# A change to a kernel

A Trainium2 kernel in raw Bass. Each change is traced through the code before it is run; then its result is given, and at the end why.

## The inputs

From the reference program:

~~~python
D_MODEL = 1024
BATCH = 1
SEQ = 128
DEPTH = 2
DEC_BATCH = 1
DEC_SEQ = 256
PAST_LEN = 128
F32 = jnp.float32
GRID_W = 64
BLOCK = 128
ROPE_BASE = 10000.0
NEG = -1e30
LN_EPS = 1e-5
RMS_EPS = 1e-6
HY_W = 256
HY_BANDS = 16
HY_EMB = 1 + 2 * HY_BANDS
HY_FFN = 64
HY_SIN_FREQ = 1.0
HY_FAST_DECAY = 0.3
HY_SLOW_DECAY = 1.5
HY_TARGET = 1e-2
WIN_HEADS = 4
WIN_KV_HEADS = 2
WIN_HD = 64
WINDOW = 128
RET_HEADS = 4
RET_DK = 64
RET_DV = 128
MLA_HEADS = 4
MLA_Q_LORA = 256
MLA_KV_LORA = 128
MLA_NOPE = 64
MLA_ROPE = 32
MLA_V = 64
N_EXPERTS = 16
N_GROUPS = 4
TOP_K = 2
D_EXPERT = 256
ROUTE_SCALE = 2.5
N_BRANCH = 4
ALPHA = (2.0 * DEPTH) ** 0.25
BETA = (8.0 * DEPTH) ** -0.25
COL_SIZES = (3 * HY_W,
             WIN_HEADS * WIN_HD, WIN_KV_HEADS * WIN_HD, WIN_KV_HEADS * WIN_HD,
             RET_HEADS * RET_DK, RET_HEADS * RET_DK, RET_HEADS * RET_DV, RET_HEADS * RET_DV,
             MLA_Q_LORA, MLA_KV_LORA, MLA_ROPE,
             N_BRANCH * D_MODEL)
~~~

The reference program's inputs, by name, type and shape:

~~~text
x_prompt: float32 [1, 128, 1024]
x_sample: float32 [1, 256, 1024]
cache_win_k: float32 [1, 2, 128, 2, 64]
cache_win_v: float32 [1, 2, 128, 2, 64]
cache_mla_ckv: float32 [1, 2, 128, 128]
cache_mla_krope: float32 [1, 2, 128, 32]
state_ret_fwd: float32 [1, 2, 4, 64, 128]
state_ret_bwd: float32 [1, 2, 4, 64, 128]
c: float32 [1, 1024]
c_ctx: float32 [1024]
w_ada: float32 [2, 1024, 6144]
b_ada: float32 [2, 6144]
w_in: float32 [2, 1024, 7328]
hy_conv_w: float32 [2, 3, 768]
hy_conv_b: float32 [2, 768]
hy_w1: float32 [2, 33, 64]
hy_b1: float32 [2, 64]
hy_w2: float32 [2, 64, 64]
hy_b2: float32 [2, 64]
hy_w3: float32 [2, 64, 1024]
hy_bias: float32 [2, 2, 256]
win_sink: float32 [2, 4]
ret_decay_fwd: float32 [2, 4]
ret_decay_bwd: float32 [2, 4]
mla_q_norm: float32 [2, 256]
mla_kv_norm: float32 [2, 128]
mla_w_uq: float32 [2, 256, 384]
mla_w_ukv: float32 [2, 128, 512]
w_br_a: float32 [2, 256, 1024]
w_br_b: float32 [2, 256, 1024]
w_br_c: float32 [2, 512, 1024]
w_br_d: float32 [2, 256, 1024]
w_out: float32 [2, 1024, 1024]
ln1_g: float32 [2, 1024]
ln1_b: float32 [2, 1024]
ln2_g: float32 [2, 1024]
ln2_b: float32 [2, 1024]
router_w: float32 [1024, 16]
router_b: float32 [16]
moe_w_gate: float32 [2, 16, 1024, 256]
moe_w_up: float32 [2, 16, 1024, 256]
moe_w_down: float32 [2, 16, 256, 1024]
~~~

## The kernel

This version passes the check below. Parts that the changes do not touch are left out, as marked.

~~~python
import math
from contextlib import ExitStack
import numpy as np
# ... lines 4 to 9 stand in the diff
AX = mybir.AxisListType
P = 128
D = 1024
DT = D // P
DEPTH = 2
LP, LS = 128, 256
TOK = LP + LS
NT = TOK // P
# ... lines 18 to 23 left out
WIN_HD = 64
# ... lines 25 to 27 left out
N_EXPERTS, N_GROUPS, D_EXPERT = 16, 4, 256
EPG = N_EXPERTS // N_GROUPS
# ... lines 30 to 33 left out
TWO_PI_A = 6.28125
TWO_PI_B = 2.0 * math.pi - TWO_PI_A
# ... lines 36 to 47 stand in the diff
        return f"a{n // ADA_UNITS}" if n % ADA_UNITS == ADA_UNITS - 1 else None
    if unit.startswith("out"):
# ... lines 50 to 62 left out
def ada(n):
    return (f"a{n}", [f"ada{ADA_UNITS * n + i}" for i in range(ADA_UNITS)], [f"a{n}"])
# ... lines 65 to 71 stand in the diff
         ("fil2", [], ["fil2"]),
# ... lines 73 to 125 left out
    s += [("g1", [], [f"g1{c}{h}" for c in range(2) for h in range(2)]),
          ("out", [f"out{k}" for k in range(DT)], [f"out{t}{h}" for t in range(NT) for h in range(2)]),
# ... lines 128 to 133 stand in the diff
JOBS = [j for _, _, js in stages() for j in js]
UNIT_AT = {u: i for i, u in enumerate(UNITS)}
UNITS_BEFORE = [len(UNITS[s::SLOTS]) for s in range(SLOTS)]
UNITS_LAYER = [n + N_EXPERTS for n in UNITS_BEFORE]
MOE_SLOT = [(len(UNITS) + j) % SLOTS for j in range(SLOTS)]
IN_UNITS = ([f"hy{i}" for i in range(6)] + ["rk0", "rk1", "rq0", "rq1"] + [f"rv{i}" for i in range(4)]
            + [f"rg{i}" for i in range(4)] + ["wq0", "wq1", "wk", "wv", "cq0", "cq1", "ck", "krope"]
            + [f"g{d}{b}" for d in range(DT) for b in range(4)])
# ... lines 142 to 147 stand in the diff
PARTS = [("conv_w", 18), ("conv_b", 6), ("hy_bias", 4), ("hy_b1", 1), ("hy_b2", 1), ("hy_w1", HY_FFN),
# ... lines 149 to 156 left out
N_PARAM = _at
# ... lines 158 to 164 stand in the diff
    CONST_AT[_n] = (_at, _w)
    _at += _w
N_CONST = _at
def shape_constants():
# ... lines 169 to 213 left out
    cb, sb = rope(WIN_HD)
    c["cos_b"], c["sin_b"] = np.tile(cb, (2, 1)), np.tile(sb, (2, 1))
    cd, sd = rope(ROPE)
    for n, a in (("cos_d", cd), ("sin_d", sd)):
        m = np.zeros((P, LS))
# ... lines 219 to 223 left out
    c["l_minus_i"] = np.broadcast_to(LS - np.arange(LS) * 1.0, (P, LS))
# ... lines 225 to 231 stand in the diff
            np.ascontiguousarray(decay.astype(np.float32)))
def build(nc, x_in, cond, units_ada, units_in, units_br, units_out, units_moe, params, hy_w3, ln_rows, router_w,
          router_b, consts, dist, hy_decay, y_prompt, y_sample, new_k, new_v, new_ckv, new_krope, new_rf, new_rb):
    comb_dram = nc.dram_tensor("combine_rows", [N_EXPERTS, TOK], F32, kind="Internal").ap()
    with ExitStack() as ctx:
        def sb(name, shape):
            return ctx.enter_context(nc.sbuf_tensor(name, shape, F32))
        def raw_sem(name):
            return ctx.enter_context(nc.semaphore(name))
        psum = ctx.enter_context(nc.psum_tensor("psum", [P, BANKS, 512], F32))
        ring = sb("ring", [P, SLOTS, DT, P])
# ... lines 243 to 257 stand in the diff
        rg = sb("rg", [P, NT, 512])
        rqd = sb("rqd", [P, 2, 2, LS])
        kd = sb("kd", [P, 2, HEADS, 64])
        st_out = sb("st_out", [64, 2, HEADS * DV])
        qB = sb("qB", [P, 2, TOK])
        kB = sb("kB", [P, TOK])
        vB = sb("vB", [P, NT, P])
        rt_tmp = sb("rt_tmp", [P, 3, LS])
# ... lines 266 to 277 stand in the diff
            if len(shape) == 2:
                return v.rearrange("p (a b) -> p a b", a=shape[0])
            if len(shape) == 3:
                return v.rearrange("p (a b c) -> p a b c", a=shape[0], b=shape[1])
            return v
# ... lines 283 to 285 left out
        def const(name):
            a, w = CONST_AT[name]
            return cst[:, a:a + w]
# ... lines 289 to 304 left out
        cb = region(R1, 5120, 2, TOK)
        hid = region(R1, 5888, 2, TOK)
        sg = region(R1, 6656, 2, TOK)
# ... lines 308 to 319 left out
        S = region(RE, 0, HEADS, TOK)
# ... lines 321 to 329 left out
        comb = region(R1, 7680, NT, N_EXPERTS)
        combT = region(R1, 7680 + 64, TOK)
        scores = region(R1, 7680 + 512, NT * N_GROUPS, EPG)
        kout = region(R1, 9216, P)
        fc = region(RE, TOK, TOK)
        sqj = region(RE, 2048, 256)
        upd = region(RE, 0, 2, 512)
# ... lines 337 to 342 stand in the diff
        filled = [raw_sem(f"bank_filled{b}") for b in range(BANKS)]
        drained = [raw_sem(f"bank_drained{b}") for b in range(BANKS)]
        zeros = ctx.enter_context(nc.sbuf_tensor("zeros", [P, 512], BF16))
        per_layer = {}
        def sem(name, increments):
            s = raw_sem(name)
            per_layer[name] = increments
            return s
        def nth(l, s, k):
            return l * per_layer[s.name] + k
        ada_used = sem("ada_used", ADA_BLOCKS * (ADA_UNITS - 1))
# ... lines 354 to 359 stand in the diff
        cond_ready = raw_sem("cond_ready")
# ... lines 361 to 370 left out
        hT_even, hT_odd = sem("hT_even", 8), sem("hT_odd", 8)
# ... lines 372 to 404 left out
        yb_ready, yd_ready = sem("yb_ready", 3), sem("yd_ready", 3)
# ... lines 406 to 411 stand in the diff
        comb_stored = sem("comb_stored", 16)
        cb_ready = [sem(f"cb_ready{i}", 8 * 16) for i in range(2)]
        silu_ready = sem("silu_ready", 32)
        hid_ready = sem("hid_ready", 32)
        x2_ready = sem("x2_ready", 1)
        outs_stored = sem("outs_stored", 6 * 16)
        def settle(eng):
            eng.sem_inc(settled, 1)
        def bank(job):
            return JOB_AT[job] % BANKS
        def filling(l, job):
            return l * JOBS_LAYER[bank(job)] + JOB_AT[job] // BANKS + 2
        def draining(l, job):
            return l * JOBS_LAYER[bank(job)] + JOB_AT[job] // BANKS + 1
# ... lines 426 to 432 left out
        def _(sp):
            sp.dma_start(cst[:], consts).then_inc(cst_ready, 16)
            sp.dma_start(rw[:], router_w).then_inc(cst_ready, 16)
            sp.dma_start(rb[:], router_b).then_inc(cst_ready, 16)
            sp.dma_start(condS[:], cond).then_inc(cst_ready, 16)
            sp.dma_start(X[:], x_in).then_inc(cst_ready, 16)
# ... lines 439 to 448 left out
            def wait_read(sp, l, u):
                if (job := reader(u)) is not None:
                    sp.wait_ge(filled[bank(job)], filling(l, job))
                    psum[:, bank(job), :]
                elif u.startswith("ada"):
                    n = int(u[3:])
                    sp.wait_ge(ada_used, nth(l, ada_used, (ADA_UNITS - 1) * (n // ADA_UNITS) + n % ADA_UNITS + 1))
                else:
                    sp.wait_ge(out_used, nth(l, out_used, int(u[3:]) + 1))
            with sp.Fori(0, DEPTH) as l:
                for i, u in enumerate(UNITS):
                    s = i % SLOTS
# ... lines 461 to 472 stand in the diff
                        sp.dma_start(prm[:], params[l]).then_inc(prm_ready, 16)
                for j, s in enumerate(MOE_SLOT):
                    wait_read(sp, l, UNITS[len(UNITS) - SLOTS + j])
# ... lines 476 to 486 stand in the diff
            sp.dma_start(y_sample, X[:, 1:NT, :]).then_inc(y_stored, 16)
            sp.wait_ge(y_stored, 32)
            sp.wait_ge(outs_stored, DEPTH * 6 * 16)
        @block.tensor
        def _(pe):
# ... lines 492 to 498 stand in the diff
            pe.wait_ge(zeros_ready, 1)
            layer = ExitStack()
            l = layer.enter_context(pe.Fori(0, DEPTH))
            mm = nc.tensor.matmul
            def project(u, job):
                pe.wait_ge(slot_loaded[slot_of(u)], loading(l, u))
                w = ring[:, slot_of(u), :, :]
                pe.wait_ge(drained[bank(job)], draining(l, job))
# ... lines 507 to 510 left out
            def project_rows(us, job):
                s = UNIT_AT[us[0]] % SLOTS
                for u in us:
                    pe.wait_ge(slot_loaded[slot_of(u)], loading(l, u))
                    ring[:, slot_of(u), :, :]
                for t in range(NT):
                    pe.wait_ge(drained[bank(f"{job}{t}")], draining(l, f"{job}{t}"))
# ... lines 518 to 522 left out
            def turn_rows(job, parts):
                pe.wait_ge(drained[bank(job)], draining(l, job))
                o = psum[:, bank(job), :]
                at = 0
                for a in parts:
                    n, m = a.shape[0], a.shape[1]
                    i = nc.tensor.transpose(o[0:m, at:at + n], a, ident[0:n, 0:n])
                    at += n
                i.then_inc(filled[bank(job)], 1)
            def do_gate(d, b):
                project(f"g{d}{b}", f"gate{d}{b}")
            def dft(order):
                pe.wait_ge(vtok_ready, nth(l, vtok_ready, 3 * order + 3))
                for f in range(FT):
                    pe.wait_ge(drained[bank(f"U{order}{f}")], draining(l, f"U{order}{f}"))
# ... lines 538 to 546 left out
            def idft(order, name):
                pe.wait_ge(Yc_ready, nth(l, Yc_ready, order + 1))
                pe.wait_ge(Ys_ready, nth(l, Ys_ready, order + 1))
                for ct in range(2):
                    pe.wait_ge(drained[bank(f"{name}{ct}")], draining(l, f"{name}{ct}"))
# ... lines 552 to 559 left out
            def modulation(us, job):
                pe.wait_ge(drained[bank(job)], draining(l, job))
                o = psum[:, bank(job), :]
                for n, u in enumerate(us):
# ... lines 564 to 574 stand in the diff
                        i.then_inc(ada_used, 1)
            def modulation_columns(n):
                pe.wait_ge(mod_rows_ready, nth(l, mod_rows_ready, n + 1))
                pe.wait_ge(drained[bank(f"m{n}")], draining(l, f"m{n}"))
                o = psum[:, bank(f"m{n}"), :]
                for j in range(ADA_UNITS):
                    i = mm(o[:, 2 * j:2 * j + 2], mod_rows[n][:, j * P:(j + 1) * P], const("row_sel"),
                           start=True, stop=True)
                i.then_inc(filled[bank(f"m{n}")], 1)
            def rows_of(job, col, ready):
                pe.wait_ge(mod_ready, nth(l, mod_ready, ready))
                for c in range(2):
                    for h in range(2):
                        pe.wait_ge(drained[bank(f"{job}{c}{h}")], draining(l, f"{job}{c}{h}"))
# ... lines 589 to 593 left out
            def attend_scores(n, t):
                for h in range(HEADS):
                    pe.wait_ge(drained[bank(f"s{n}{t}{h}")], draining(l, f"s{n}{t}{h}"))
# ... lines 597 to 614 left out
            def attend_out(n, t):
                pe.wait_ge(PT_ready, nth(l, PT_ready, (0 if n == "B" else 12) + 4 * t + 4))
                pe.wait_ge(drained[bank(f"o{n}{t}")], draining(l, f"o{n}{t}"))
# ... lines 618 to 634 left out
            for name, us, js in stages():
                if name == "fil1":
                    pe.wait_ge(prm_ready, nth(l, prm_ready, 16))
                    pe.wait_ge(drained[bank("fil1")], draining(l, "fil1"))
# ... lines 639 to 646 left out
                elif name == "fil2":
                    pe.wait_ge(sin_ready, nth(l, sin_ready, 1))
                    pe.wait_ge(drained[bank("fil2")], draining(l, "fil2"))
# ... lines 650 to 823 left out
                elif name == "rD":
                    pe.wait_ge(qD_ready, nth(l, qD_ready, 4))
                    for x in range(2):
                        pe.wait_ge(drained[bank(f"rD{x}")], draining(l, f"rD{x}"))
# ... lines 828 to 854 left out
                elif name.startswith("br"):
# ... lines 856 to 861 left out
                    pe.wait_ge(slot_loaded[slot_of(f"br{d}a")], loading(l, f"br{d}a"))
                    pe.wait_ge(slot_loaded[slot_of(f"br{d}b")], loading(l, f"br{d}b"))
# ... lines 864 to 867 left out
                    for b, n in enumerate((2, 2, 4, 2)):
                        pe.wait_ge(drained[bank(f"br{d}{b}")], draining(l, f"br{d}{b}"))
# ... lines 870 to 879 left out
                elif name == "out":
                    pe.wait_ge(merged_ready, nth(l, merged_ready, 8))
                    for j in js:
                        pe.wait_ge(drained[bank(j)], draining(l, j))
                        psum[:, bank(j), :]
                    for k in range(DT):
                        pe.wait_ge(slot_loaded[slot_of(f"out{k}")], loading(l, f"out{k}"))
                        w = ring[:, slot_of(f"out{k}"), :, :].rearrange("p a b -> p (a b)")
                        for n, (t, h) in enumerate((t, h) for t in range(NT) for h in range(2)):
                            i = mm(psum[:, bank(js[n]), :], merged[:, k, t * P:(t + 1) * P], w[:, h * 512:(h + 1) * 512],
                                   start=k == 0, stop=k == DT - 1, skip_group_check=True)
# ... lines 891 to 894 left out
                elif name == "rt":
                    pe.wait_ge(hT_even, nth(l, hT_even, 8))
# ... lines 897 to 935 stand in the diff
            layer.close()
        @block.gpsimd
        def _(pool):
            nc.gpsimd.memset(zeros[:], 0.0).then_inc(zeros_ready, 1)
            layer = ExitStack()
            l = layer.enter_context(pool.Fori(0, DEPTH))
# ... lines 942 to 987 left out
            pool.dma_start(comb_dram, combT[0:N_EXPERTS, :]).then_inc(comb_stored, 16)
            pool.wait_ge(comb_stored, nth(l, comb_stored, 16))
            settle(pool)
            for i in range(2):
                pool.dma_start(cb[:, i, :], comb_dram[i:i + 1, :].to_broadcast([P, TOK])).then_inc(cb_ready[i], 16)
            with pool.Fori(1, N_EXPERTS // 2) as it:
                for i in range(2):
                    pool.wait_ge(hid_ready, l * 32 + it * 4 + 2 * i - 2)
                    settle(pool)
                    pool.dma_start(cb[:, i, :], comb_rows[it, i].to_broadcast([P, TOK])).then_inc(cb_ready[i], 16)
            layer.close()
        @block.scalar
        def _(act):
            F = nc.scalar.activation
            act.wait_ge(cst_ready, 80)
            F(condS[:], condS[:], ACT.Silu).then_inc(cond_ready, 1)
# ... lines 1004 to 1028 left out
            def take_gate(d, b):
                if d >= 4:
                    act.wait_ge(merged_ready, nth(l, merged_ready, d - 3))
# ... lines 1032 to 1037 stand in the diff
            l = layer.enter_context(act.Fori(0, DEPTH))
            for name, us, js in stages():
                if name[0] == "a":
# ... lines 1041 to 1048 left out
                    F(mod_rows[n], psum[:, bank(name), :], ACT.Copy).then_inc(drained[bank(name)], 1)
                    act.drain().then_inc(mod_rows_ready, 1)
                elif name in ("hT", "h2T"):
                    act.wait_ge(mod_ready, nth(l, mod_ready, ADA_FIRST if name == "hT" else ADA_BLOCKS))
# ... lines 1053 to 1061 left out
                elif name in ("fil1", "fil2"):
# ... lines 1063 to 1083 left out
                    F(dkc[:, 1, :], lg[:, 4:8], ACT.Exp, scale=const("p_bwd")).then_inc(E_act, 1)
                elif name == "K":
                    for j in js:
                        f = int(j[2])
                        act.wait_ge(filled[bank(j)], filling(l, j))
                        F((Kc if j[1] == "c" else Ks)[:, f, :], psum[:, bank(j), :], ACT.Copy).then_inc(drained[bank(j)], 1)
                        act.drain().then_inc(K_ready, 1)
                elif name == "rk":
                    for j in range(2):
                        act.wait_ge(filled[bank(f"rk{j}")], filling(l, f"rk{j}"))
                        F(rk[:, j, :], psum[:, bank(f"rk{j}"), 0:TOK], ACT.Copy, scale=64.0 ** -0.5).then_inc(drained[bank(f"rk{j}")], 1)
                        act.drain().then_inc(rk_ready, 1)
                elif name == "rq":
                    for j in range(2):
                        act.wait_ge(filled[bank(f"rq{j}")], filling(l, f"rq{j}"))
                        F(rq[:, j, :], psum[:, bank(f"rq{j}"), 0:TOK], ACT.Copy).then_inc(drained[bank(f"rq{j}")], 1)
                        act.drain().then_inc(rq_ready, 1)
                elif name in ("rv0", "rv1"):
# ... lines 1102 to 1104 left out
                    for t in range(NT):
                        act.wait_ge(filled[bank(f"{name}{t}")], filling(l, f"{name}{t}"))
                        F(rv[:, t, c:c + 256], psum[:, bank(f"{name}{t}"), 0:256], ACT.Copy).then_inc(drained[bank(f"{name}{t}")], 1)
# ... lines 1108 to 1114 left out
                elif name in ("U0", "U1"):
                    for f in range(FT):
# ... lines 1117 to 1120 left out
                        F(U[:, f, :, :].rearrange("p a b -> p (a b)"), psum[:, bank(f"{name}{f}"), :], ACT.Copy).then_inc(drained[bank(f"{name}{f}")], 1)
                        act.drain().then_inc(U_ready, 1)
                elif name == "wq":
                    for j in range(2):
                        act.wait_ge(filled[bank(f"wq{j}")], filling(l, f"wq{j}"))
                        F(qB[:, j, :], psum[:, bank(f"wq{j}"), 0:TOK], ACT.Copy).then_inc(drained[bank(f"wq{j}")], 1)
                        act.drain().then_inc(qB_raw, 1)
                elif name == "wk":
                    act.wait_ge(filled[bank("wk")], filling(l, "wk"))
                    F(kB[:], psum[:, bank("wk"), 0:TOK], ACT.Copy).then_inc(drained[bank("wk")], 1)
                    act.drain().then_inc(kB_raw, 1)
                elif name == "wv":
                    act.wait_ge(filled[bank("wv")], filling(l, "wv"))
                    F(vB[:].rearrange("p a b -> p (a b)"), psum[:, bank("wv"), 0:TOK], ACT.Copy).then_inc(drained[bank("wv")], 1)
# ... lines 1135 to 1139 left out
                elif name == "rs":
                    for x in range(2):
                        act.wait_ge(filled[bank(js[x])], filling(l, js[x]))
                        F(st_out[:, x, :], psum[:, bank(js[x]), :][0:64, :], ACT.Copy).then_inc(drained[bank(js[x])], 1)
# ... lines 1144 to 1163 left out
                elif name[:2] in ("pB", "pD"):
                    n = P if name[2] == "0" else TOK
                    for h in (1, 3):
                        act.wait_ge(filled[bank(js[h])], filling(l, js[h]))
                        F(PT[:, h, 0:n], psum[:, bank(js[h]), :][:, 0:n], ACT.Copy).then_inc(drained[bank(js[h])], 1)
                        act.drain().then_inc(PT_ready, 1)
                elif name == "dT":
# ... lines 1171 to 1175 left out
                    F(ckvT, psum[:, bank("ckT"), 0:TOK], ACT.Copy).then_inc(drained[bank("ckT")], 1)
                    act.drain().then_inc(dT_ready, 1)
                elif name == "qD":
                    for h in range(HEADS):
                        act.wait_ge(filled[bank(js[h])], filling(l, js[h]))
                        F(qD[0:QK, h, :], psum[:, bank(js[h]), :][0:QK, 0:TOK], ACT.Copy).then_inc(drained[bank(js[h])], 1)
                        act.drain().then_inc(qD_ready, 1)
                elif name == "kD":
                    for h in range(HEADS):
                        act.wait_ge(filled[bank(js[h])], filling(l, js[h]))
                        F(kD[0:NOPE, h, :], psum[:, bank(js[h]), :][0:NOPE, :], ACT.Copy).then_inc(drained[bank(js[h])], 1)
                        act.drain().then_inc(kD_nope, 1)
                elif name == "vD":
                    for x in range(2):
                        act.wait_ge(filled[bank(js[x])], filling(l, js[x]))
                        F(vD[:, 2 * x:2 * x + 2, :].rearrange("p a b -> p (a b)"), psum[:, bank(js[x]), :], ACT.Copy).then_inc(drained[bank(js[x])], 1)
                        act.drain().then_inc(vD_ready, 1)
                elif name == "ycT":
                    for k in range(4):
# ... lines 1195 to 1200 stand in the diff
                        act.wait_ge(filled[bank("oD2")], filling(l, "oD2"))
# ... lines 1202 to 1204 left out
                    for c in range(2):
                        for h in range(2):
                            act.wait_ge(filled[bank(f"{name}{c}{h}")], filling(l, f"{name}{c}{h}"))
                            F(out[:, c, h * 512:(h + 1) * 512], psum[:, bank(f"{name}{c}{h}"), :], ACT.Copy).then_inc(drained[bank(f"{name}{c}{h}")], 1)
# ... lines 1209 to 1224 stand in the diff
        def _(dve):
# ... lines 1226 to 1283 left out
            def update(js, gbc, g_row):
# ... lines 1285 to 1292 left out
                norm_rows(1, g_row)
# ... lines 1294 to 1299 stand in the diff
            dve.wait_ge(prm_ready, nth(l, prm_ready, 16))
            for name, us, js in stages():
# ... lines 1302 to 1315 left out
                elif name in ("hT", "h2T"):
                    s, sc = (0, 8) if name == "hT" else (24, 32)
                    for d in range(0, DT, 2):
# ... lines 1319 to 1324 left out
                        dve.drain().then_inc(hT_even, 1)
# ... lines 1326 to 1573 left out
                    dve.drain().then_inc(merged_ready, 1)
                elif name == "out":
# ... lines 1576 to 1582 stand in the diff
                    bg = b3.rearrange("p (g e) -> p g e", e=EPG)
                    sc = scores.rearrange("p g e -> p (g e)")
                    V.tensor_tensor(b3.rearrange("p (t e) -> p t e", t=NT), sc.rearrange("p (t e) -> p t e", t=NT),
                                    rb[:].rearrange("p (a e) -> p a e", a=1).to_broadcast([P, NT, N_EXPERTS]), ALU.add)
                    dve.drain()
                    def ranks(v, n, rank, big, ties):
                        shape = [P, n, EPG, EPG]
# ... lines 1590 to 1628 left out
                    V.tensor_tensor(comb, sel.rearrange("p (t e) -> p t e", t=NT),
# ... lines 1630 to 1649 stand in the diff
            dve.sem_inc(layer_free, 1)
            layer.close()
def kernel(**inputs):
# ... lines 1653 to 1662 left out
    wq = wq.reshape(DEPTH, D, 4, 64)[:, :, [0, 2, 1, 3]].reshape(DEPTH, D, 256)
    kr = np.concatenate([kr, np.zeros((DEPTH, D, P - ROPE), np.float32)], 2)
    g = g.reshape(DEPTH, D, 4, DT, P).transpose(0, 1, 3, 2, 4).reshape(DEPTH, D, 4 * D)
    arrays = {
        "units_ada": k_tiles(a["w_ada"]),
# ... lines 1668 to 1674 stand in the diff
    arrays["units_br"] = np.ascontiguousarray(
        br.reshape(DEPTH, 2, 5, P, DT, P).transpose(0, 4, 1, 3, 2, 5)).reshape(DEPTH, 2 * DT, P, 5 * P)
    up = [a[n].reshape(DEPTH, N_EXPERTS, DT, P, 2, P).transpose(0, 1, 4, 3, 2, 5).reshape(DEPTH, N_EXPERTS, 2, P, D)
          for n in ("moe_w_gate", "moe_w_up")]
    gu = np.stack(up, 3).reshape(DEPTH, N_EXPERTS, 4, P, D)
    down = a["moe_w_down"].reshape(DEPTH, N_EXPERTS, 2, P, D)
    arrays["units_moe"] = np.ascontiguousarray(np.concatenate([gu, down], 2))
    arrays["ln_rows"] = np.ascontiguousarray(np.broadcast_to(
# ... lines 1683 to 1689 stand in the diff
        out = np.zeros((DEPTH, P, int(np.prod(x.shape[2:]))), np.float32)
        out[:, at:at + x.shape[1]] = x.reshape(x.shape[0], x.shape[1], -1)
        return out
    def wide(x):
        return np.broadcast_to(x[:, None], (DEPTH, P) + x.shape[1:])
# ... lines 1695 to 1733 left out
    for n, shape in outs.items():
# ... lines 1735 to 1741 left out
~~~

## The check

Each version is built for the chip and then run in the instruction-level simulator with its race detector on. The run must end, and the outputs must be finite and agree with the reference within bounds. A version can fail by a data race, a semaphore race, a deadlock, NaN or inf, wrong values, a read of memory that it has not written, or a refusal by the build. The simulator fills memory that was never written with NaN and refuses most reads of bytes that still belong to an earlier tile.

## Change 1, to the kernel above

~~~diff
--- before.py
+++ after.py
@@ -4,6 +4,7 @@
 import concourse.bass as bass
 from concourse import mybir
 F32 = mybir.dt.float32
+F32R = mybir.dt.float32r
 BF16 = mybir.dt.bfloat16
 ALU = mybir.AluOpType
 ACT = mybir.ActivationFunctionType
@@ -36,12 +37,14 @@
 ROUND = 1.5 * 2.0 ** 23
 PI_BELOW = 3.1415925
 SLOTS = 6
+SPLIT_SLOTS = 3
 BANKS = 8
 ADA_UNITS = 4
 ADA_BLOCKS = 6 * D // (ADA_UNITS * P)
 ADA_FIRST = 2 * D // (ADA_UNITS * P)
 FT = 3
-COND_ROWS = 32
+GROUP = 32
+GROUPS = P // GROUP
 def reader(unit):
     if unit.startswith("ada"):
         n = int(unit[3:])
@@ -65,7 +68,7 @@
 def mod(n):
     return (f"m{n}", [], [f"m{n}"])
 def stages():
-    s = [ada(0), ada(1), mod(0), ada(2), mod(1), ada(3), mod(2), mod(3),
+    s = [ada(0), ada(1), ada(2), ada(3), mod(0), mod(1), mod(2), mod(3),
          ("hT", [], [f"hT{d}" for d in range(DT)]),
          ("fil1", [], ["fil1"]),
          ("hy", [f"hy{i}" for i in range(6)], [f"hy{i}" for i in range(6)]),
@@ -128,6 +131,7 @@
           ("g2", [], [f"g2{c}{h}" for c in range(2) for h in range(2)]),
           ("h2T", [], [f"h2T{d}" for d in range(DT)]),
           ("rt", [], ["rt"]),
+          ("rl", [], ["rl"]),
           ("cbT", [], ["cbT"])]
     return s
 UNITS = [u for _, us, _ in stages() for u in us]
@@ -142,6 +146,7 @@
 SUM_JOBS = [f"sum{t}{h}" for t in range(NT) for h in range(2)]
 JOB_AT = {j: i for i, j in enumerate(JOBS)}
 JOBS_BEFORE = [len(JOBS[b::BANKS]) for b in range(BANKS)]
+assert JOB_AT["cbT"] % BANKS > 1
 GATE_BANK, UP_BANK, SUM_BANK = 0, 1, 2
 JOBS_LAYER = [n + (2 * N_EXPERTS if b < SUM_BANK else 1) for b, n in enumerate(JOBS_BEFORE)]
 JOB_AT |= {j: BANKS * JOBS_BEFORE[SUM_BANK + n] + SUM_BANK + n for n, j in enumerate(SUM_JOBS)}
@@ -158,7 +163,7 @@
 CONSTS = [("fwd_s", 2 * 2 * LS), ("fwd_p", 2 * LP), ("inv_s", 2 * 2 * LS), ("inv_p", 2 * LP), ("zT", TOK),
           ("ident", P), ("perm_b", P), ("perm_d", ROPE), ("cos_b", LS), ("sin_b", LS), ("cos_d", LS), ("sin_d", LS),
           ("mask", 2 * P), ("i_plus_1", LS), ("l_minus_i", LS), ("p_fwd", 1), ("p_bwd", 1), ("tie", EPG * EPG),
-          ("row_sel", 2)]
+          ("row_sel", 2), ("expert_sel", N_EXPERTS)]
 CONST_AT = {}
 _at = 0
 for _n, _w in CONSTS:
@@ -225,7 +230,8 @@
     c["p_fwd"] = (P - 1.0 - np.arange(P))[:, None]
     c["p_bwd"] = np.arange(P)[:, None] * 1.0
     c["tie"] = np.broadcast_to((np.arange(EPG)[None, :] < np.arange(EPG)[:, None]).astype(float).ravel(), (P, EPG * EPG))
-    c["row_sel"] = np.tile(np.concatenate([np.eye(2), np.zeros((COND_ROWS - 2, 2))]), (P // COND_ROWS, 1))
+    for n, w in (("row_sel", 2), ("expert_sel", N_EXPERTS)):
+        c[n] = np.tile(np.eye(GROUP)[:, :w], (GROUPS, 1))
     block = np.concatenate([np.asarray(c[n], np.float32).reshape(P, w) for n, w in CONSTS], 1)
     dist = np.stack([P + i - j, np.maximum(i - j, 0), np.maximum(j - i, 0), P + j - i, i >= j, j >= i], 1)
     return (np.ascontiguousarray(block), np.ascontiguousarray(dist.astype(np.float32)),
@@ -243,15 +249,17 @@
         X = sb("X", [P, NT, D])
         hT = sb("hT", [P, DT, TOK])
         modT = sb("modT", [P, 48, 2])
-        condS = sb("condS", [P, DT, COND_ROWS])
+        condS = sb("condS", [P, DT, GROUP])
         nmean = sb("nmean", [P, NT, 2])
         prm = sb("prm", [P, N_PARAM])
         cst = sb("cst", [P, N_CONST])
-        rw = sb("rw", [P, DT, N_EXPERTS])
+        rw = sb("rw", [P, DT, GROUP])
         rb = sb("rb", [P, N_EXPERTS])
+        R1_at = nc.sbuf_base
         R1 = sb("R1", [P, 10752])
         GR = sb("GR", [P, 6144])
         RE = sb("RE", [P, 3328])
+        mixers_at = nc.sbuf_base
         rk = sb("rk", [P, 2, TOK])
         rq = sb("rq", [P, 2, TOK])
         rv = sb("rv", [P, NT, 512])
@@ -266,12 +274,23 @@
         yaT = sb("yaT", [P, 2, TOK])
         ybT = sb("ybT", [P, 2, TOK])
         ydT = sb("ydT", [P, 2, TOK])
+        mixers_end = nc.sbuf_base
         stats = sb("stats", [P, NT, 2, 6])
         mv = sb("mv", [P, 6, 2])
         rstd = sb("rstd", [P, 6])
         sm = sb("sm", [P, 5, HEADS])
         lg = sb("lg", [P, 12])
         dkc = sb("dkc", [P, 2, HEADS])
+        split_at = [mixers_at]
+        def split(name, *shape):
+            t = nc.alloc_sbuf_tensor_at(name, [P, *shape], F32R, offset=split_at[0])
+            split_at[0] += 4 * int(np.prod(shape))
+            assert split_at[0] <= mixers_end
+            return t
+        w_hi, w_lo = split("w_hi", SPLIT_SLOTS, DT * P), split("w_lo", SPLIT_SLOTS, DT * P)
+        h_lo = split("h_lo", DT, TOK)
+        hid_hi, hid_lo = split("hid_hi", 2, TOK), split("hid_lo", 2, TOK)
+        h_hi = nc.alloc_sbuf_tensor_at("h_hi", [P, DT, TOK], F32R, offset=R1_at)
         def region(t, at, *shape):
             n = int(np.prod(shape))
             v = t[:, at:at + n]
@@ -337,6 +356,7 @@
         mod_rows = ([region(R1, 512 * n, 512) for n in range(ADA_FIRST)]
                     + [region(R1, 9472 + 512 * (n % 2), 512) for n in range(ADA_FIRST, ADA_BLOCKS)])
         rows = region(R1, 7680 + 1024, 640)
+        rt_rows = region(R1, 9472, TOK)
         comb_rows = comb_dram.rearrange("(a b) (c n) -> a b c n", b=2, c=1)
         slot_loaded = [raw_sem(f"slot_loaded{s}") for s in range(SLOTS)]
         layer_free = raw_sem("layer_free")
@@ -354,6 +374,9 @@
         mod_rows_ready = sem("mod_rows_ready", ADA_BLOCKS)
         out_used = sem("out_used", DT - 1)
         down_used = sem("down_used", 2 * N_EXPERTS)
+        w_hi_ready = sem("w_hi_ready", 6 * N_EXPERTS)
+        w_lo_ready = sem("w_lo_ready", 6 * N_EXPERTS)
+        h_split = sem("h_split", DT)
         zeros_ready = raw_sem("zeros_ready")
         settled = raw_sem("settled")
         cst_ready = raw_sem("cst_ready")
@@ -406,6 +429,8 @@
         gate_ready = sem("gate_ready", 32)
         merged_ready = sem("merged_ready", 8)
         g1_ready, g2_ready = sem("g1_ready", 4), sem("g2_ready", 4)
+        rt_rows_ready = sem("rt_rows_ready", 1)
+        h_hi_ready = sem("h_hi_ready", DT)
         scores_ready = sem("scores_ready", 1)
         comb_ready = sem("comb_ready", 1)
         combT_ready = sem("combT_ready", 1)
@@ -461,12 +486,7 @@
                     if i >= SLOTS:
                         wait_read(sp, l, UNITS[i - SLOTS])
                     else:
-                        j = MOE_SLOT.index(s)
-                        if j < 4:
-                            b = (GATE_BANK, UP_BANK)[j % 2]
-                            sp.wait_ge(filled[b], l * JOBS_LAYER[b] + 1)
-                        else:
-                            sp.wait_ge(down_used, l * 2 * N_EXPERTS + 1)
+                        sp.wait_ge(w_lo_ready, nth(l, w_lo_ready, MOE_SLOT.index(s) + 1))
                     src = source(l, u)
                     sp.dma_start(slot(s)[:, 0:src.shape[1]], src).then_inc(slot_loaded[s], 16)
                     if i == 1:
@@ -476,11 +496,7 @@
                     sp.dma_start(slot(s), units_moe[l, 0, j]).then_inc(slot_loaded[s], 16)
                 with sp.Fori(1, N_EXPERTS) as e:
                     for j, s in enumerate(MOE_SLOT):
-                        if j < 4:
-                            b = (GATE_BANK, UP_BANK)[j % 2]
-                            sp.wait_ge(filled[b], l * JOBS_LAYER[b] + e * 2 + JOBS_BEFORE[b] + j // 2)
-                        else:
-                            sp.wait_ge(down_used, l * 2 * N_EXPERTS + e * 2 + j - 4)
+                        sp.wait_ge(w_lo_ready, l * (6 * N_EXPERTS) + e * 6 + j + 1)
                         sp.dma_start(slot(s), units_moe[l, e, j]).then_inc(slot_loaded[s], 16)
             sp.wait_ge(x2_ready, DEPTH)
             sp.dma_start(y_prompt, X[:, 0, :]).then_inc(y_stored, 16)
@@ -492,7 +508,8 @@
             for b in range(BANKS):
                 pe.sem_inc(drained[b], 1)
                 pe.sem_inc(filled[b], 1)
-            pe.sem_inc(down_used, 1)
+            pe.sem_inc(down_used, 2)
+            pe.sem_inc(w_lo_ready, SLOTS)
             pe.sem_inc(layer_free, 1)
             pe.wait_ge(cst_ready, 80)
             pe.wait_ge(cond_ready, 1)
@@ -564,11 +581,10 @@
                     pe.wait_ge(slot_loaded[slot_of(u)], loading(l, u))
                     w = ring[:, slot_of(u), :, :]
                     settle(pe)
-                    groups = P // COND_ROWS
                     for k in range(DT):
-                        r = slice(COND_ROWS * (k % groups), COND_ROWS * (k % groups + 1))
-                        i = mm(o[r, n * P:(n + 1) * P], condS[:, k, :], w[:, k, :], start=k < groups,
-                               stop=k >= DT - groups, skip_group_check=True)
+                        r = slice(GROUP * (k % GROUPS), GROUP * (k % GROUPS + 1))
+                        i = mm(o[r, n * P:(n + 1) * P], condS[:, k, :], w[:, k, :], start=k < GROUPS,
+                               stop=k >= DT - GROUPS, skip_group_check=True)
                     if n == len(us) - 1:
                         i.then_inc(filled[bank(job)], 1)
                     else:
@@ -897,39 +913,67 @@
                     pe.wait_ge(hT_odd, nth(l, hT_odd, 8))
                     pe.wait_ge(drained[bank("rt")], draining(l, "rt"))
                     o = psum[:, bank("rt"), :]
+                    settle(pe)
+                    for k in range(DT):
+                        r = slice(GROUP * (k % GROUPS), GROUP * (k % GROUPS + 1))
+                        i = mm(o[r, 0:TOK], rw[:, k, :], hT[:, k, :], start=k < GROUPS, stop=k >= DT - GROUPS,
+                               skip_group_check=True)
+                    i.then_inc(filled[bank("rt")], 1)
+                elif name == "rl":
+                    pe.wait_ge(rt_rows_ready, nth(l, rt_rows_ready, 1))
+                    pe.wait_ge(drained[bank("rl")], draining(l, "rl"))
+                    o = psum[:, bank("rl"), :]
                     for t in range(NT):
-                        for k in range(DT):
-                            i = mm(o[:, t * 16:(t + 1) * 16], hT[:, k, t * P:(t + 1) * P], rw[:, k, :],
-                                   start=k == 0, stop=k == DT - 1)
-                    i.then_inc(filled[bank("rt")], 1)
+                        i = mm(o[:, t * N_EXPERTS:(t + 1) * N_EXPERTS], rt_rows[:, t * P:(t + 1) * P],
+                               const("expert_sel"), start=True, stop=True)
+                    i.then_inc(filled[bank("rl")], 1)
                 elif name == "cbT":
-                    pe.wait_ge(comb_ready, nth(l, comb_ready, 1))
-                    turn_rows("cbT", [comb[:, t, :] for t in range(NT)])
+                    pass
                 else:
                     raise AssertionError(name)
+            def gate_up(e, j, first=False):
+                f, b = j // 2, (GATE_BANK, UP_BANK)[j % 2]
+                pe.wait_ge(w_lo_ready, l * (6 * N_EXPERTS) + e * 6 + SLOTS + j + 1)
+                hi, lo = w_hi[:, j % SPLIT_SLOTS, :], w_lo[:, j % SPLIT_SLOTS, :]
+                pe.wait_ge(drained[b], l * JOBS_LAYER[b] + e * 2 + JOBS_BEFORE[b] + f + 1)
+                o = psum[:, b, 0:TOK]
+                for k in range(DT):
+                    c = slice(k * P, (k + 1) * P)
+                    if first:
+                        pe.wait_ge(h_split, nth(l, h_split, k + 1))
+                    mm(o, hi[:, c], h_hi[:, k, :], start=k == 0, stop=False)
+                    mm(o, hi[:, c], h_lo[:, k, :], start=False, stop=False)
+                    i = mm(o, lo[:, c], h_hi[:, k, :], start=False, stop=k == DT - 1)
+                i.then_inc(filled[b], 1)
+            def down(e, f):
+                j = 4 + f
+                pe.wait_ge(w_lo_ready, l * (6 * N_EXPERTS) + e * 6 + SLOTS + j + 1)
+                hi, lo = w_hi[:, j % SPLIT_SLOTS, :], w_lo[:, j % SPLIT_SLOTS, :]
+                pe.wait_ge(hid_ready, l * 32 + e * 2 + f + 1)
+                for t in range(NT):
+                    a_hi, a_lo = hid_hi[:, f, t * P:(t + 1) * P], hid_lo[:, f, t * P:(t + 1) * P]
+                    for h in range(2):
+                        o, c = psum[:, SUM_BANK + 2 * t + h, :], slice(h * 512, (h + 1) * 512)
+                        mm(o, a_hi, hi[:, c], start=False, stop=False, skip_group_check=True)
+                        mm(o, a_hi, lo[:, c], start=False, stop=False, skip_group_check=True)
+                        i = mm(o, a_lo, hi[:, c], start=False, stop=False, skip_group_check=True)
+                i.then_inc(down_used, 1)
+            gate_up(0, 0, first=True)
+            gate_up(0, 1)
+            gate_up(0, 2)
+            pe.wait_ge(comb_ready, nth(l, comb_ready, 1))
+            turn_rows("cbT", [comb[:, t, :] for t in range(NT)])
+            gate_up(0, 3)
             for b in range(SUM_BANK, BANKS):
                 pe.wait_ge(drained[b], l * JOBS_LAYER[b] + JOBS_BEFORE[b] + 1)
                 mm(psum[:, b, :], zeros[:, 0:P], zeros[:, :], start=True, stop=False, skip_group_check=True)
-            with pe.Fori(0, N_EXPERTS) as e:
-                def expert_unit(j):
-                    s = MOE_SLOT[j]
-                    pe.wait_ge(slot_loaded[s], l * (16 * UNITS_LAYER[s]) + e * 16 + 16 * (UNITS_BEFORE[s] + 1))
-                    return ring[:, s, :, :]
-                for f in range(2):
-                    for x, b in ((0, GATE_BANK), (1, UP_BANK)):
-                        w = expert_unit(2 * f + x)
-                        pe.wait_ge(drained[b], l * JOBS_LAYER[b] + e * 2 + JOBS_BEFORE[b] + f + 1)
-                        for k in range(DT):
-                            i = mm(psum[:, b, 0:TOK], w[:, k, :], hT[:, k, :], start=k == 0, stop=k == DT - 1)
-                        i.then_inc(filled[b], 1)
-                for f in range(2):
-                    w = expert_unit(4 + f).rearrange("p a b -> p (a b)")
-                    pe.wait_ge(hid_ready, l * 32 + e * 2 + f + 1)
-                    for t in range(NT):
-                        for h in range(2):
-                            i = mm(psum[:, SUM_BANK + 2 * t + h, :], hid[:, f, t * P:(t + 1) * P],
-                                   w[:, h * 512:(h + 1) * 512], start=False, stop=False, skip_group_check=True)
-                    i.then_inc(down_used, 1)
+            down(0, 0)
+            down(0, 1)
+            with pe.Fori(1, N_EXPERTS) as e:
+                for j in range(4):
+                    gate_up(e, j)
+                down(e, 0)
+                down(e, 1)
             for b in range(SUM_BANK, BANKS):
                 mm(psum[:, b, :], zeros[:, 0:P], zeros[:, :], start=False, stop=True,
                    skip_group_check=True).then_inc(filled[b], 1)
@@ -1032,6 +1076,23 @@
                 act.wait_ge(filled[bank(f"gate{d}{b}")], filling(l, f"gate{d}{b}"))
                 F(gates[:, 4 * (d % 4) + b, :], psum[:, bank(f"gate{d}{b}"), 0:TOK], ACT.Sigmoid).then_inc(drained[bank(f"gate{d}{b}")], 1)
                 act.drain().then_inc(gate_ready, 1)
+            def high_part(e, j, layer_first=False):
+                s = MOE_SLOT[j]
+                act.wait_ge(slot_loaded[s], l * (16 * UNITS_LAYER[s]) + e * 16 + 16 * (UNITS_BEFORE[s] + 1))
+                if layer_first:
+                    pass
+                elif j in (1, 2):
+                    act.wait_ge(down_used, l * 32 + e * 2 + j)
+                else:
+                    b, n = {0: (UP_BANK, 0), 3: (GATE_BANK, 1), 4: (UP_BANK, 1), 5: (GATE_BANK, 2)}[j]
+                    act.wait_ge(filled[b], l * JOBS_LAYER[b] + e * 2 + JOBS_BEFORE[b] + n)
+                F(w_hi[:, j % SPLIT_SLOTS, :], ring[:, s, :, :].rearrange("p a b -> p (a b)"), ACT.Copy)
+                act.drain().then_inc(w_hi_ready, 1)
+            def silu_gate(e, f):
+                b = GATE_BANK
+                act.wait_ge(filled[b], l * JOBS_LAYER[b] + e * 2 + JOBS_BEFORE[b] + f + 2)
+                F(sg[:, f, :], psum[:, b, 0:TOK], ACT.Silu).then_inc(drained[b], 1)
+                act.drain().then_inc(silu_ready, 1)
             for t in range(NT):
                 plain_norm(xn1, t, t + 1)
             act.drain().then_inc(xn_ready, 1)
@@ -1195,6 +1256,11 @@
                         act.wait_ge(filled[bank(js[k])], filling(l, js[k]))
                         F(ycT[:, k, :], psum[:, bank(js[k]), :][:, 0:TOK], ACT.Copy).then_inc(drained[bank(js[k])], 1)
                         act.drain().then_inc(o_ready, 1)
+                elif name == "out":
+                    act.wait_ge(filled[bank("g111")], filling(l, "g111"))
+                    psum[:, bank("g111"), :]
+                    for j in range(3):
+                        high_part(0, j, layer_first=True)
                 elif name in ("g1", "g2"):
                     out = g1bc if name == "g1" else g2bc
                     if name == "g2":
@@ -1209,16 +1275,32 @@
                             act.drain().then_inc(g1_ready if name == "g1" else g2_ready, 1)
                 elif name == "rt":
                     act.wait_ge(filled[bank("rt")], filling(l, "rt"))
-                    F(scores.rearrange("p a b -> p (a b)"), psum[:, bank("rt"), 0:NT * N_EXPERTS], ACT.Sigmoid).then_inc(drained[bank("rt")], 1)
+                    F(rt_rows, psum[:, bank("rt"), 0:TOK], ACT.Copy).then_inc(drained[bank("rt")], 1)
+                    act.drain().then_inc(rt_rows_ready, 1)
+                    act.wait_ge(hT_even, nth(l, hT_even, 8))
+                    for d in range(DT):
+                        F(h_hi[:, d, :], hT[:, d, :], ACT.Copy)
+                        act.drain().then_inc(h_hi_ready, 1)
+                elif name == "rl":
+                    act.wait_ge(filled[bank("rl")], filling(l, "rl"))
+                    F(scores.rearrange("p a b -> p (a b)"), psum[:, bank("rl"), 0:NT * N_EXPERTS], ACT.Sigmoid).then_inc(drained[bank("rl")], 1)
                     act.drain().then_inc(scores_ready, 1)
                 if name == "g2":
                     norms(xn2)
-            with act.Fori(0, N_EXPERTS) as e:
-                for f in range(2):
-                    b = GATE_BANK
-                    act.wait_ge(filled[b], l * JOBS_LAYER[b] + e * 2 + JOBS_BEFORE[b] + f + 2)
-                    F(sg[:, f, :], psum[:, b, 0:TOK], ACT.Silu).then_inc(drained[b], 1)
-                    act.drain().then_inc(silu_ready, 1)
+            silu_gate(0, 0)
+            high_part(0, 3)
+            high_part(0, 4)
+            silu_gate(0, 1)
+            high_part(0, 5)
+            with act.Fori(1, N_EXPERTS) as e:
+                high_part(e, 0)
+                high_part(e, 1)
+                high_part(e, 2)
+                silu_gate(e, 0)
+                high_part(e, 3)
+                high_part(e, 4)
+                silu_gate(e, 1)
+                high_part(e, 5)
             norms(xn1)
             layer.close()
         @block.vector
@@ -1294,6 +1376,33 @@
                 variance(1, NT + 1)
                 norm_rows(2, g_row)
                 variance(2, NT + 2)
+            def low_part(it, i, j):
+                dve.wait_ge(w_hi_ready, l * (6 * N_EXPERTS) + it * 12 + 6 * i + j + 1)
+                V.tensor_tensor(w_lo[:, j % SPLIT_SLOTS, :], ring[:, MOE_SLOT[j], :, :].rearrange("p a b -> p (a b)"),
+                                w_hi[:, j % SPLIT_SLOTS, :].bitcast(F32), ALU.subtract)
+                dve.drain().then_inc(w_lo_ready, 1)
+            def hidden(it, i, f):
+                b = UP_BANK
+                n = 2 * i + f
+                dve.wait_ge(filled[b], l * JOBS_LAYER[b] + it * 4 + JOBS_BEFORE[b] + n + 2)
+                dve.wait_ge(silu_ready, l * 32 + it * 4 + n + 1)
+                V.tensor_tensor(hid[:, f, :], psum[:, b, 0:TOK], sg[:, f, :], ALU.mult).then_inc(drained[b], 1)
+                dve.drain()
+                if f == 0:
+                    dve.wait_ge(cb_ready[i], l * 128 + it * 16 + 16)
+                V.tensor_tensor(hid[:, f, :], hid[:, f, :], cb[:, i, :], ALU.mult)
+                dve.drain()
+                V.tensor_copy(hid_hi[:, f, :], hid[:, f, :])
+                dve.drain()
+                V.tensor_tensor(hid_lo[:, f, :], hid[:, f, :], hid_hi[:, f, :].bitcast(F32), ALU.subtract)
+                dve.drain().then_inc(hid_ready, 1)
+            def second_expert(it):
+                for j in range(4):
+                    low_part(it, 1, j)
+                hidden(it, 1, 0)
+                low_part(it, 1, 4)
+                low_part(it, 1, 5)
+                hidden(it, 1, 1)
             for t in range(NT):
                 variance(t, NT + t)
             l = layer.enter_context(dve.Fori(0, DEPTH))
@@ -1576,7 +1685,14 @@
                     dve.wait_ge(g1_ready, nth(l, g1_ready, 4))
                     dve.wait_ge(lnr_ready, nth(l, lnr_ready, 16))
                     update(js, g1bc, 0)
+                    for j in range(3):
+                        low_part(0, 0, j)
                 elif name == "rt":
+                    for d in range(DT):
+                        dve.wait_ge(h_hi_ready, nth(l, h_hi_ready, d + 1))
+                        V.tensor_tensor(h_lo[:, d, :], hT[:, d, :], h_hi[:, d, :].bitcast(F32), ALU.subtract)
+                        dve.drain().then_inc(h_split, 1)
+                elif name == "rl":
                     dve.wait_ge(scores_ready, nth(l, scores_ready, 1))
                     G = NT * N_GROUPS
                     b3 = rows[:, 0:48]
@@ -1630,20 +1746,23 @@
                                     wsum.rearrange("p (t a) -> p t a", a=1).to_broadcast([P, NT, N_EXPERTS]), ALU.mult)
                     dve.drain().then_inc(comb_ready, 1)
                 elif name == "cbT":
+                    low_part(0, 0, 3)
                     dve.wait_ge(filled[bank("cbT")], filling(l, "cbT"))
                     V.tensor_copy(combT[0:N_EXPERTS, :], psum[:, bank("cbT"), :][0:N_EXPERTS, 0:TOK]).then_inc(drained[bank("cbT")], 1)
                     dve.drain().then_inc(combT_ready, 1)
-            with dve.Fori(0, N_EXPERTS // 2) as it:
-                for i in range(2):
-                    dve.wait_ge(cb_ready[i], l * 128 + it * 16 + 16)
-                    for f in range(2):
-                        b = UP_BANK
-                        n = 2 * i + f
-                        dve.wait_ge(filled[b], l * JOBS_LAYER[b] + it * 4 + JOBS_BEFORE[b] + n + 2)
-                        dve.wait_ge(silu_ready, l * 32 + it * 4 + n + 1)
-                        V.tensor_tensor(hid[:, f, :], psum[:, b, 0:TOK], sg[:, f, :], ALU.mult).then_inc(drained[b], 1)
-                        dve.drain()
-                        V.tensor_tensor(hid[:, f, :], hid[:, f, :], cb[:, i, :], ALU.mult).then_inc(hid_ready, 1)
+            hidden(0, 0, 0)
+            low_part(0, 0, 4)
+            low_part(0, 0, 5)
+            hidden(0, 0, 1)
+            second_expert(0)
+            with dve.Fori(1, N_EXPERTS // 2) as it:
+                for j in range(4):
+                    low_part(it, 0, j)
+                hidden(it, 0, 0)
+                low_part(it, 0, 4)
+                low_part(it, 0, 5)
+                hidden(it, 0, 1)
+                second_expert(it)
             dve.wait_ge(g2_ready, nth(l, g2_ready, 4))
             update(SUM_JOBS, g2bc, 2)
             dve.drain().then_inc(x2_ready, 1)
@@ -1668,7 +1787,8 @@
         "units_in": k_tiles(np.concatenate([hy, rk, rq, rv, rg, wq, wk, wv, cq, ck, kr, g], 2)),
         "units_out": np.ascontiguousarray(a["w_out"].reshape(DEPTH, DT, P, D)),
         "hy_w3": np.ascontiguousarray(a["hy_w3"]),
-        "router_w": np.ascontiguousarray(a["router_w"].reshape(DT, P, N_EXPERTS).transpose(1, 0, 2)),
+        "router_w": np.concatenate([a["router_w"].reshape(DT, P, N_EXPERTS).transpose(1, 0, 2),
+                                    np.zeros((P, DT, GROUP - N_EXPERTS), np.float32)], 2),
         "router_b": np.ascontiguousarray(np.broadcast_to(a["router_b"], (P, N_EXPERTS))),
     }
     br = np.concatenate([a["w_br_a"], a["w_br_b"], a["w_br_c"], a["w_br_d"]], 1)
@@ -1683,7 +1803,7 @@
         np.stack([a["ln1_g"], a["ln1_b"], a["ln2_g"], a["ln2_b"]], 1)[:, None], (DEPTH, P, 4, D)))
     arrays["x_in"] = np.ascontiguousarray(np.concatenate([a["x_prompt"][0], a["x_sample"][0]], 0)
                                           .reshape(NT, P, D).transpose(1, 0, 2))
-    arrays["cond"] = np.zeros((P, DT, COND_ROWS), np.float32)
+    arrays["cond"] = np.zeros((P, DT, GROUP), np.float32)
     arrays["cond"][:, :, 0] = a["c_ctx"].reshape(DT, P).T
     arrays["cond"][:, :, 1] = a["c"][0].reshape(DT, P).T
     def rows(x, n=P, at=0):
~~~

### Trace

1. Hunks in order.
 - F32R is added, with SPLIT_SLOTS=3 and COND_ROWS renamed GROUP=32. The ada stages are regrouped and a job "rl" is inserted before "cbT".
 - An assert keeps cbT out of banks 0 and 1. `expert_sel` joins the constants, and rw widens to [P, 8, 32].
 - F32R tensors overlay older buffers: w_hi, w_lo, h_lo, hid_hi and hid_lo from `mixers_at`, and h_hi on R1.
 - rt_rows is R1 9472..9856. New semaphores are w_hi_ready, w_lo_ready, h_split, rt_rows_ready and h_hi_ready.
 - SP now waits on w_lo_ready before expert loads and the next layer's first six units. PE starts down_used at 2 and w_lo_ready at 6.
 - The router becomes rt (transposed) plus rl. Expert matmuls become three F32R products in `gate_up` and `down`; cbT is issued after `gate_up(0, 2)`.
 - ACT gains `high_part` and `silu_gate`; DVE gains `low_part`, `hidden` and `second_expert`; expert 0 is peeled. Host arrays are padded.

2. Space of the overlay, in fp32 per partition. Is there room? The splits take 3072+3072+3072+768+768 = 10752. The buffers rk to ydT take 768+768+1536+1536+1024+512+1024+768+384+384+768+3·768 = 11776. The assert `split_at[0] <= mixers_end` holds. So w_hi covers rk, rq, rv; w_lo covers rg, rqd, kd; h_lo runs from st_out into rt_tmp; hid_hi and hid_lo cover the end of rt_tmp, yaT and part of ybT.

3. Is the first write of w_hi ordered after the mixers' reads? ACT at "out" does `act.wait_ge(filled[bank("g111")], filling(l, "g111"))`. The Trainium skill's tensor-engine page says matmuls start and complete in program order, so all PE work before g1 is finished. DVE's w_lo follows w_hi_ready. PE's reads are covered. The store of st_out goes out by DMA on lines that are left out, and whether it lands before DVE writes h_lo at "rt" cannot be settled from printed lines.

4. Does w_lo_ready count right? DVE adds 96 per layer: 3 at "out", 1 at "cbT", 2 around `hidden(0, 0, 0)`, 6 in each later expert. With the initial 6, unit (e, j) leaves 96l+6e+j+7.
 - PE waits `e * 6 + SLOTS + j + 1`, the same number.
 - SP for expert e wants unit (e-1, j): 96l+6(e-1)+j+7 = 96l+6e+j+1, as written.
 - Next layer's first units want (15, j): 96(l+1)+j+1, which nth gives.
 At l=0 the values 1..6 are met by PE's start. The ring is read by ACT, then by DVE, whose drained increment frees it, so ring reuse is ordered.

5. down_used starts at 2, and `down(e, f)` leaves 32l+2e+f+3. Unit j=1 of expert e reuses split slot 1, last used by j=4 of e-1: 32l+2(e-1)+0+3 = 32l+2e+1. The wait `l * 32 + e * 2 + j` with j=1 gives that. For j=2, reusing j=5 of e-1, it is 32l+2e+2, equal too. These two reuse waits are exact.

6. The other four reuse waits go through filled. First its scale. PE starts every bank at 1 by `pe.sem_inc(filled[b], 1)`. `filling` is index+2 with a zero-based index, consistent with that. After the JB = JOBS_BEFORE[b] ordinary fills of a layer, filled is base+JB+1, where base = l·JOBS_LAYER[b]. The expert fill (e, f) therefore leaves base+JB+2e+f+2. `silu_gate` waits `e * 2 + JOBS_BEFORE[b] + f + 2`, which matches.

7. Now `high_part`, which waits for `e * 2 + JOBS_BEFORE[b] + n` with `{0: (UP_BANK, 0), 3: (GATE_BANK, 1), 4: (UP_BANK, 1), 5: (GATE_BANK, 2)}`. Which fill does each need?
 - j=3 reuses slot 0 after `gate_up(e, 0)`, GATE f=0: needs JB+2e+2, waits JB+2e+1.
 - j=4 reuses slot 1 after `gate_up(e, 1)`, UP f=0: needs JB+2e+2, waits JB+2e+1.
 - j=5 reuses slot 2 after `gate_up(e, 2)`, GATE f=1: needs JB+2e+3, waits JB+2e+2.
 - j=0 reuses slot 0 after `gate_up(e-1, 3)`, UP f=1: needs JB+2(e-1)+1+2 = JB+2e+1, waits JB+2e.
 All four are one fill short. Does something earlier on ACT make up for it?

8. ACT's order is high 0, 1, 2, silu 0, high 3, 4, silu 1, high 5.
 - j=3 comes after `silu_gate(e, 0)`, which waits JB+2e+2 on GATE. Covered.
 - j=5 comes after `silu_gate(e, 1)`, which waits JB+2e+3. Covered.
 - j=4 has seen only GATE f=0. The UP value JB+2e+1 is, for e=0, reached by the last ordinary job of bank 1, before `gate_up(0, 1)` begins.
 - j=0 at e=1 has seen GATE f=1 of expert 0 and UP value JB+2, which is UP f=0 of expert 0. `gate_up(0, 3)` is not covered.

9. Can another edge order j=4? `slot_loaded` for (0, 4) follows only the reading of out6 by PE, long before. w_lo(0, 1) was made at "out" and does not depend on PE's reading. So once `gate_up(0, 0)` fills bank 0, PE starts `gate_up(0, 1)`: 24 F32R matmuls, each 384 columns, 16 of them reading `hi = w_hi[:, 1, :]`. ACT meanwhile does one Silu of 384 columns, `high_part(0, 3)`, then writes `w_hi[:, j % SPLIT_SLOTS, :]` with 4 % 3 = 1. DVE's `low_part(0, 0, 4)` into w_lo slot 1 rests on w_hi_ready, but it comes after `hidden(0, 0, 0)`, which waits UP JB+2; that write is safe. The w_hi write is not ordered with PE's read. A middle trip, e=7, gives JB+15 waited against JB+16 needed, and e=15 gives JB+31 against JB+32: every expert alike. This is a read/write race on SBUF.

10. Remaining places. drained for gate_up: JB+2e+f+1 is exactly all earlier drains plus the initial 1. hid_hi reuse: `hidden(e, f)` follows UP (e, f), issued by PE after `down(e-1, 1)`, so its reads are complete. h_lo feeds PE through h_split k+1, and h_hi is drained before h_hi_ready. In the router, row groups of 32 fill all 128 rows of bank "rt", and the `expert_sel` product folds four groups to 16 experts; rw's padded columns are zeros. cbT after `gate_up(0, 2)`: DVE's comb needs rl, and no fill after cbT, so no cycle shows. F32R operands are written by ACT and DVE from fp32 at one size; no printed line makes them illegal.

11. Weighing. The build and the counts of steps 4 and 5 look sound. The certain fault is in `high_part`: j=4 in layer 0, expert 0 comes first, then j=0 of expert 1, and no semaphore orders either against the matmuls reading the same w_hi slot. The st_out overlay is only a possible fault of the same kind. The forecast is a data race on w_hi, with wrong values only as a consequence.

Verdict before the run: it fails with a data race (chance of passing: 4 in 100).

### Result

The version failed with a data race.

~~~text
RaceCondition: Single-core race (core 0)
WRITE(w_hi_49) without proper synchronization with prior op READ(w_hi_49) which is PE instruction #1570, but this WRITE is only synchronized with PE instructions through #1556.
Prior Instruction I-3675 :  PE Matmult out=[dt.float32@psum_set+512:[[4096, 128], [1, 384]]] in=[dt.float32r@h_lo_51_set+1536:[[3072, 128], [1, 384]], dt.float32r@w_hi_49_set+1536:[[3072, 128], [1, 128]]] start_tensor_calc=False stop_tensor_calc=False tile_size=(128, 128) tile_position=(0, 0) 
Current Instruction I-4989 : ACT Activation wait:S[bank_filled1]>=R[Activation_tmp_4947] out=[dt.float32r@w_hi_49_set+1024:[[3072, 128], [1, 1024]]] in=[dt.float32@ring_set+2048:[[6144, 128], [1, 1024]], 0, 1, 0] func=ActivationFunctionType.Copy 
~~~

## Trying a fix

Steps 7 to 9 found this. The ACT write at `w_hi_49`+1024 waiting on `bank_filled1` is j=4; PE #1570 reads +1536, block k=4 of slot 1, into bank 1. All four `filled` waits in `high_part` need one more fill, which one line supplies.

~~~diff
--- before.py
+++ after.py
@@ -1086,5 +1086,5 @@
                 else:
                     b, n = {0: (UP_BANK, 0), 3: (GATE_BANK, 1), 4: (UP_BANK, 1), 5: (GATE_BANK, 2)}[j]
-                    act.wait_ge(filled[b], l * JOBS_LAYER[b] + e * 2 + JOBS_BEFORE[b] + n)
+                    act.wait_ge(filled[b], l * JOBS_LAYER[b] + e * 2 + JOBS_BEFORE[b] + n + 1)
                 F(w_hi[:, j % SPLIT_SLOTS, :], ring[:, s, :, :].rearrange("p a b -> p (a b)"), ACT.Copy)
                 act.drain().then_inc(w_hi_ready, 1)
~~~

The waits become JB+2e+2 for j=3 and 4, JB+2e+3 for j=5 and JB+2e+1 for j=0: exactly the fills of the last readers. None of those fills depends on the waiting copy, so no cycle appears. The count of `w_hi_ready` and the space stay as they were. A second fault in later expert trips, in layer 1's reuse of the overlay or in the numerical bounds remains possible, but the printed orderings look complete. Chance of passing: 83 in 100.

The patched version passed the check.

The patched version passed, so the w_hi race is gone in the simulator; it was not run on a chip. The patch cures it and adds no order beyond the last reader, giving up only the unsafe overlap. The try's "All four `filled` waits in `high_part` need one more fill" is too strong: j=3 and j=5 were already ordered by `silu_gate`. No run tested j=0 alone. No further place shows in the printed lines.

## Why change 1 failed

When one engine rewrites a buffer that another engine reads, the rewrite must wait for its last reader's completion; this follows from the code's slot reuse and the message. Before the change, PE read the expert weights from the ring, and SP's reload waits, `e * 2 + JOBS_BEFORE[b] + j // 2` and the one on `down_used`, asked for exactly the last reader's count. The architecture page of the Trainium skill calls unsynced concurrent access a real hazard, so a chip could read mixed weights.

The trace in hindsight. Steps 7 to 9 decided it: the value needed, the value waited for, and what ACT's earlier waits covered. They hold. The second short wait, j=0 against `gate_up(e-1, 3)`, was not reported in any run; the patched version raises it too.

Step 3 left the st_out store open on left-out lines, and step 10 left F32R legality to printed lines. The patched version keeps both, so the build and the simulator accept them.

To carry over. When a rotating buffer's rewrite waits on a counter, compute the count that the slot's last reader leaves, any preset included, and compare it with the wait. If the wait is short, check whether another wait ahead of the rewrite, on this or another semaphore, directly or through another engine, is met only after that reader has completed.
